# A change to a kernel

A Trainium2 kernel in raw Bass. Each change is traced through the code before it is run; then its result is given, and at the end why.

## The inputs

From the reference program:

~~~python
D_MODEL = 1024
BATCH = 1
SEQ = 512
DEPTH = 2
EPS = 1e-6
D_FF = 4 * D_MODEL
N_EVEN = (DEPTH + 1) // 2
N_ODD = DEPTH // 2
CHUNK = 128
BLOCK_Q = 128
REL_BUCKETS = 32
REL_MAX_DIST = 128
N_BIAS_HEADS = 8
SSD_D_INNER = D_MODEL
SSD_HEAD_DIM = 64
SSD_HEADS = SSD_D_INNER // SSD_HEAD_DIM
SSD_GROUPS = 4
SSD_STATE = 128
SSD_CONV = 4
SSD_CONV_CH = SSD_D_INNER + 2 * SSD_GROUPS * SSD_STATE
DIFF_HEADS = N_BIAS_HEADS
DIFF_HEAD_DIM = D_MODEL // (2 * DIFF_HEADS)
DIFF_QK = DIFF_HEADS * 2 * DIFF_HEAD_DIM
DIFF_V = DIFF_HEADS * 2 * DIFF_HEAD_DIM
EVEN_SPLITS = (SSD_D_INNER, SSD_CONV_CH, SSD_HEADS, DIFF_QK, DIFF_QK, DIFF_V)
EVEN_IN = sum(EVEN_SPLITS)
EVEN_MIX = SSD_D_INNER + DIFF_V
RET_HEADS = 4
RET_QK_DIM = 128
RET_V_DIM = 256
ROPE_BASE = 10000.0
SWA_HEADS = N_BIAS_HEADS
SWA_KV_HEADS = 2
SWA_HEAD_DIM = 64
WINDOW = 128
ODD_IN = sum(ODD_SPLITS)
ODD_MIX = RET_HEADS * RET_V_DIM + SWA_HEADS * SWA_HEAD_DIM
HEAD_DIM = 64
N_GDN = 6
N_NSA = 6
N_NSA_KV = 2
def setup_inputs(seed=0):
    out = dict(first_inputs(seed))
    for name, value in second_inputs(seed + 1).items():
        if name != "x":
            out[name + "_2"] = value
    return out
def setup_inputs(seed=0):
    import zlib
    import numpy as np
    out = dict(_drawn_inputs(seed))
    spreads = {}
    factors = {'e_conv_b': 5.192,
     'e_D': 8.0,
     'o_sinks': 8.0,
     'ln_mix_2': 6.505,
     'gdn_norm_2': 23.199,
     'nsa_pe_k_2': 8.0,
     'nsa_norm_2': 64.0,
     'sb_norm_2': 64.0,
     'ln_ffn_2': 8.0,
     'ln_ple_2': 64.0,
     'ple_norm_2': 184.601,
     'ln_final_2': 170.0,
     'nsa_pe_v_2': 8.0}
    for name, (base, spread) in spreads.items():
        noise = np.random.default_rng([zlib.crc32(name.encode()), seed]).standard_normal(out[name].shape)
        drawn = base * np.exp(spread * noise) if base else spread * noise
        out[name] = jnp.asarray(drawn.astype(out[name].dtype))
    for name, factor in factors.items():
        out[name] = (out[name] * factor).astype(out[name].dtype)
    return out
~~~

## The kernel

This version passes the check below. Parts that the changes do not touch are left out, as marked.

~~~python
from contextlib import ExitStack, contextmanager
import numpy as np
import concourse.bass as bass
from concourse import mybir
P = 128
F32 = mybir.dt.float32
F32R = mybir.dt.float32r
I32 = mybir.dt.int32
ACT = mybir.ActivationFunctionType
ALU = mybir.AluOpType
AX = mybir.AxisListType.X
D = 1024
DT = D // P
S = 512
TC = S // P
EPS = 1e-6
NEG = -1e30
COLS = 512
SLOTS = 2
# ... lines 20 to 37 left out
    for order, (program, begin, length) in enumerate(threads):
        waiting.append([begin, order, begin, length, program(eng)])
    while waiting:
        first = min(waiting, key=lambda thread: thread[:2])
# ... lines 42 to 47 left out
    def __init__(self, begin, length):
        self.begin, self.length = begin, length
        self.programs = {"sync": None, "tensor": None, "vector": None, "scalar": None, "gpsimd": None}
# ... lines 51 to 61 left out
    def __init__(self, k):
        self.k, self.nc = k, k.nc
        self.stack = ExitStack()
        self.held = []
        self.lanes = []
    def __enter__(self):
        return self
    def sbuf(self, name, shape):
        return self.stack.enter_context(self.k.sbuf(name, shape))
    def psum(self, name, shape):
        return self.stack.enter_context(self.k.psum(name, shape))
    def semaphores(self, lane, names):
        made = [self.stack.enter_context(self.nc.semaphore(f"{lane}_{name}")) for name in names.split()]
        self.held += made
        return made
    def lane(self, begin, length):
        self.lanes.append(Lane(begin, length))
        return self.lanes[-1]
# ... lines 80 to 86 left out
                def _(sp):
                    weave(sp, self.threads("sync"))
                @block.tensor
                def _(pe):
                    weave(pe, self.threads("tensor"))
                @block.vector
                def _(dve):
                    weave(dve, self.threads("vector"))
                @block.scalar
                def _(act):
                    weave(act, self.threads("scalar"))
                @block.gpsimd
                def _(pool):
                    weave(pool, self.threads("gpsimd"))
# ... lines 101 to 128 left out
    row, col = i[:, None] % HD, np.arange(HD)[None, :]
# ... lines 130 to 133 left out
    first = (row // 2 == col // 2)
# ... lines 135 to 141 left out
    def __init__(self, nc):
        self.nc = nc
        self.named = {}
        self.at = {}
# ... lines 146 to 148 left out
    def sbuf(self, name, shape, dtype=F32):
        return self.nc.sbuf_tensor(self.unique(name), shape, dtype)
# ... lines 151 to 153 left out
def split_input(k):
    with k.sbuf("h_hi", [P, DT, S]) as k.h_hi, k.sbuf("h_lo", [P, DT, S]) as k.h_lo:
        yield
def bias_window(rows, head, heads, at, width, n=S + P):
# ... lines 158 to 165 left out
    ring = flat[:, 0:8 * D].rearrange("p (u n) -> p u n", u=4)
    x_rows = flat[:, 8 * D:12 * D].rearrange("p (c n) -> p c n", c=TC)
    sq = flat[:, 12 * D:16 * D].rearrange("p (f n) -> p f n", f=DT)
    acc, rstd = scratch[:, 0:2 * D], scratch[:, 3 * D:3 * D + S]
    at = 2 * D
    vec_rows = scratch[:, at:at + 3 * P].rearrange("p (g n) -> p g n", g=3)
    at = 3 * D + S
    tab = scratch[0:REL_BUCKETS, at:at + HEADS + S]
    values, near = scratch[0:HEADS, at + 2 * S:at + 3 * S + P], scratch[0:HEADS, 6 * D:6 * D + BAND + P]
    at = 5 * D + S
# ... lines 176 to 191 left out
        banks = r.psum("opening_banks", [P, 8, S])
# ... lines 193 to 197 left out
        lane = r.lane(0.0, 1.0)
# ... lines 199 to 305 left out
def modulation_lane(k, r, lane, name, a, blocks, ring, acc, time_of, taken):
# ... lines 307 to 311 left out
    def _(sp):
        for n in range(CHUNKS):
            b, c = divmod(n, DT)
            s, part = blocks[b]
# ... lines 316 to 344 left out
        for (s, part), wait in zip(blocks, done):
# ... lines 346 to 352 left out
def shift_lane(k, r, lane, name, gain, shift, rstd, temp, split=True):
    nc = k.nc
    (scaled, hi_done, h_ready) = r.semaphores(name, "scaled hi_done h_ready")
    @lane.scalar
    def _(act):
        for f in range(DT):
            yield 0.8 + 1.4 * f
            act.wait_ge(scaled, f + 1)
            nc.scalar.activation(k.h_hi[:, f, :].bitcast(F32R), temp[:, f, :], ACT.Identity, bias=shift(f)).then_inc(hi_done, 1)
# ... lines 362 to 382 left out
def norm_into(k, gain, shift=None, whole=None):
# ... lines 384 to 391 left out
    ):
        hT = normed if whole is None else whole
# ... lines 394 to 408 left out
        def _(pe):
            for f in range(DT):
                pe.wait_ge(squared, f + 1)
                last = nc.tensor.matmul(stat[:, :], k.at["ones"], hT[:, f, :], start=(f == 0), stop=(f == DT - 1))
            last.then_inc(stat_done, 1)
        @block.vector
        def _(dve):
            dve.wait_ge(rstd_done, 1)
            for f in range(DT):
                nc.vector.scalar_tensor_tensor(hT[:, f, :], k.xT[:, f, :], gain(f), rstd[:, :],
                                               ALU.mult, ALU.mult).then_inc(scaled, 1)
            if whole is None:
                for f in range(DT):
                    dve.wait_ge(hi_done, f + 1)
                    keep_lo(nc, k.h_lo[:, f, :], hT[:, f, :], k.h_hi[:, f, :])
def inverse_root(k, act, out, log, total, scale, log_done, nth=1):
    nc = k.nc
    nc.scalar.activation(log, total, ACT.Ln, bias=k.at["eps"][0:log.shape[0], :], scale=scale).then_inc(log_done, 1)
    act.wait_ge(log_done, nth)
    return nc.scalar.activation(out, log, ACT.Exp, scale=-0.5)
def copy_out(nc, engine, dst, src, scale=None):
    if engine == "act":
        return nc.scalar.activation(dst, src, ACT.Copy, scale=1.0 if scale is None else scale)
# ... lines 432 to 435 left out
CONV = 4
XBC_T = 16
# ... lines 438 to 448 stand in the diff
        inverse_root(k, act, rstd, log_ms, stat, 1.0 / D, log_done).then_inc(rstd_done, 1)
        for f in range(DT):
            yield 0.6 + 0.04 * f
            act.wait_ge(scaled, f + 1)
            if shift is None:
                step = keep_hi(nc, k.h_hi[:, f, :], hT[:, f, :])
            else:
                step = nc.scalar.activation(k.h_hi[:, f, :].bitcast(F32R), hT[:, f, :], ACT.Identity, bias=shift(f))
            step.then_inc(hi_done, 1)
    @lane.tensor
# ... lines 459 to 469 stand in the diff
            yield 0.6 + 0.04 * f
            if f < DT:
                nc.vector.scalar_tensor_tensor(hT[:, f, :], k.xT[:, f, :], gain(f), rstd, ALU.mult, ALU.mult).then_inc(scaled, 1)
            if f:
                dve.wait_ge(hi_done, f)
# ... lines 475 to 479 left out
                step.then_inc(h_ready, 1)
    return h_ready
class Item:
    def __init__(self, kind, load, at, width, out, chunks=(), scale=None, tile=0, func=None, moving=None, ready=(), each=()):
        self.kind, self.load, self.at, self.width, self.out = kind, load, at, width, out
        self.chunks, self.scale, self.tile, self.func, self.moving, self.ready, self.each = chunks, scale, tile, func, moving, ready, each
# ... lines 486 to 492 stand in the diff
    widths = [sum(width for _, width in pieces) for pieces in ranges]
    n_parts = [-(-width // P) for width in widths]
    parts_before = [sum(n_parts[:n]) for n in range(len(ranges) + 1)]
# ... lines 496 to 499 left out
    (landed0, landed1, hi_done, lo_done, item_done, even_freed, odd_freed, tap_done, second_done, third_done, conv_done, silu_done,
     rows_out, feat_out) = r.semaphores(
        "items", "landed0 landed1 hi_done lo_done item_done even_freed odd_freed tap_done second_done third_done conv_done silu_done "
# ... lines 503 to 518 stand in the diff
    def view(m):
        item = items[m]
        if item.kind == "rows":
# ... lines 522 to 529 left out
    def leave(engine, m):
# ... lines 531 to 535 left out
        else:
            step = copy_out(nc, engine, item.out, view(m), item.scale)
        return step.then_inc(freed[m % 2], 1)
# ... lines 539 to 544 stand in the diff
            at = 0
            for col, width in pieces:
                sp.dma_start(ring[:, n % 2, :, at:at + width], views[n][:, :, bass.ds(col, width)]).then_inc(landed[n % 2], 16)
                at += width
    @lane.tensor
    def _(pe):
        for m, item in enumerate(items):
            yield item.begin
            if m >= 2:
                pe.wait_ge(freed[m % 2], m // 2)
# ... lines 555 to 585 left out
    def _(act):
        steps = [(split_time(part), 0, part) for part in range(len(parts))]
        for m, item in enumerate(items):
            end = item.begin + item.length
            if item.kind == "conv":
                steps += [(end, 2, m), (end + 3.0, 3, m)]
            elif owner(m) == "act":
                steps.append((end, 1, m))
        for time, what, n in in_order(steps):
# ... lines 595 to 601 stand in the diff
            elif what == 1:
                act.wait_ge(item_done, n + 1)
                leave("act", n)
            elif what == 2:
                act.wait_ge(item_done, n + 1)
                nc.scalar.activation(items[n].out, banks[:, n % 2, :], ACT.Copy, scale=tap(items[n].tile, 3)).then_inc(tap_done, 1)
            else:
# ... lines 609 to 613 left out
                step.then_inc(silu_done, 1)
    @lane.vector
    def _(dve):
        steps = [(split_time(part) + 0.1, 0, part) for part in range(len(parts))]
        for m, item in enumerate(items):
            end = item.begin + item.length
# ... lines 620 to 643 left out
def ssd_steps_lane(k, r, early, lane, a, decays, rows, tmp, dt_t, stat, dt_ready):
    nc = k.nc
    H = SSD_HEADS
# ... lines 647 to 649 left out
    (rows_in, turn_done, step, neg_a, d_copied, exp_done, log_done, exact_done, dt_done, sum_done, steps_ready) = r.semaphores(
        "steps", "rows_in turn_done step neg_a d_copied exp_done log_done exact_done dt_done sum_done steps_ready")
# ... lines 652 to 656 left out
    def _(sp):
        for i, name in enumerate(("e_dt_bias", "e_A_log", "e_D")):
            sp.dma_start(rows[:, i, :], a[name][0].partition_broadcast(P)).then_inc(rows_in, 16)
        yield 0.0
# ... lines 661 to 717 left out
def scan_lane(k, r, lane, xbc, z, decays, scratch, banks, waits, ROUND):
    nc = k.nc
    H, G, R, N = SSD_HEADS, SSD_G, SSD_HEADS // SSD_G, SSD_HEADS * SSD_P
    dt, dt_a, eacs, to_end, total = (decays[:, i, :] for i in range(5))
    x_rows, x_dt, x_end, y, state = (scratch[:, i * N:(i + 1) * N].rearrange("p (h d) -> p h d", h=H) for i in range(5))
    at = 5 * N
# ... lines 724 to 782 left out
                nc.tensor.matmul(banks[:, 4 + g % 2, :], k.at["after"], steps[:, g % 2, :, :], start=True, stop=True).then_inc(seg_done, 1)
# ... lines 784 to 897 left out
HEADS = 8
# ... lines 899 to 910 left out
    bias = r.sbuf("diff_bias", [P, 2, S])
    neg_max, sums, weight = (r.sbuf(name, [P, DEEP_D, 2]) for name in ("diff_max", "diff_sums", "diff_weight"))
    sq, rstd = r.sbuf("diff_sq", [P, S]), r.sbuf("diff_rstd", [P, S])
    logits, turned, out_ps, stat = banks[:, 0:2, :], banks[:, 2, :], banks[:, 3:5, :], banks[:, 5, :]
    (bias_in0, bias_in1, logit_done, shifted, exp_done, recip_done, lam_done, scaled, mixed, turn_done, turn_out, pv_done, sq_done,
     stat_done, log_done, rstd_done, head_done) = r.semaphores(
# ... lines 917 to 1046 left out
class Block:
    def __init__(self, kind, source, tiles, width=COLS, rows=False, evac=None, moving=None, ready=None, pieces=1, gap=0.0, after=None, conv=None, owner=None):
        self.kind, self.source, self.tiles, self.width, self.rows = kind, source, tiles, width, rows
        self.evac, self.moving, self.ready, self.pieces, self.gap, self.after, self.conv = evac, moving, ready, pieces, gap, after, conv
# ... lines 1051 to 1054 left out
        self.begin, self.owner = 0.0, owner
        self.frees = []
        self.leaves = []
    def part(self, x, q):
        if self.kind == "down":
            return x[:, 0:self.tiles * D].rearrange("p (c n) -> p c n", n=D)[:, :, 2 * P * q:2 * P * (q + 1)]
        return x[:, 0:self.tiles * self.width].rearrange("p (c n) -> p c n", n=self.width)[:, 2 * q:2 * q + 2, :]
    def held(self, x, q):
        if self.kind == "down":
# ... lines 1064 to 1074 stand in the diff
        self.landed = (self.landed0, self.landed1)
        self.n_used = 0
        at = begin
        before = 0
# ... lines 1079 to 1084 left out
        self.end = at
# ... lines 1086 to 1094 left out
        before = self.holder(n, q)
# ... lines 1096 to 1098 left out
def weights_lane(ch, lane):
    k, blocks = ch.k, ch.blocks
    nc = k.nc
    @lane.sync
    def _(sp):
        for n, b in enumerate(blocks):
# ... lines 1105 to 1113 left out
            width = whole.shape[2] // b.pieces
# ... lines 1115 to 1131 left out
    def _(dve):
        for n, b in enumerate(blocks):
            for q in range(b.quarters):
                yield ch.split_time(n, q) + 1.1
                dve.wait_ge(ch.hi_done, b.before + q + 1)
                keep_lo(nc, b.held(ch.w_lo, q), ch.raw(n, q), b.held(ch.w_hi, q)).then_inc(ch.lo_done, 1)
def up_lane(ch, lane, name, numbers, first_set, finish_dst=None, owner=None, hooks={}):
    k, nc, out = ch.k, ch.k.nc, ch.out
    blocks = [ch.blocks[n] for n in numbers]
    conv = [b for b in blocks if b.conv is not None]
    (bank_done, act_freed, dve_freed, tap_done, second_done, silu_done, finished, sums_done, sums_out) = ch.r.semaphores(
        name, "bank_done act_freed dve_freed tap_done second_done silu_done finished sums_done sums_out")
    hook_order = sorted(hooks)
    if conv:
        acc = ch.acc
# ... lines 1147 to 1168 left out
    def _(pe):
        for i, b in enumerate(blocks):
            for q in range(b.quarters):
                hi, lo = b.held(ch.w_hi, q), b.held(ch.w_lo, q)
                for j in range(b.js):
# ... lines 1174 to 1192 left out
                    for e in range(2):
# ... lines 1194 to 1198 left out
                        w_hi, w_lo = hi[:, e, :], lo[:, e, :]
# ... lines 1200 to 1270 left out
    blocks = [ch.blocks[n] for n in numbers]
# ... lines 1272 to 1304 left out
    def _(act):
        for i, b in enumerate(blocks):
            yield slot_time(i)
            for wait in source_ready(i) + slots(i)[2]:
                act.wait_ge(*wait)
            keep_hi(nc, slots(i)[0][:, 0:b.tiles, :], source_of(i)).then_inc(m_hi_done, 1)
    @lane.vector
    def _(dve):
        for i, b in enumerate(blocks):
            yield slot_time(i) + (1.9 if i else 1.8)
            dve.wait_ge(m_hi_done, i + 1)
            keep_lo(nc, slots(i)[1][:, 0:b.tiles, :], source_of(i), slots(i)[0][:, 0:b.tiles, :]).then_inc(m_lo_done, 1)
    return y_done
def residual_lane(ch, lane, name, last, y_done, temp, post=None, partial=None):
    k, nc, out = ch.k, ch.k.nc, ch.out
    T0, group = last.begin + last.length, last.quarter / 2
    (added, pool_added, y0_kept, squared, stat_done, log_done, rstd_done, built) = ch.r.semaphores(
        name, "added pool_added y0_kept squared stat_done log_done rstd_done built")
# ... lines 1323 to 1326 left out
        def _(dve):
            for f in range(DT):
                yield y_end(f) + 0.2
                dve.wait_ge(y_done, f + 1)
                nc.vector.tensor_tensor(k.xT[:, f, :], out[:, f, :], k.xT[:, f, :], ALU.add).then_inc(added, 1)
# ... lines 1332 to 1364 left out
    def _(pool):
        for f in on_pool:
            yield built_time(f) + 0.8
            pool.wait_ge(built, f + 1)
            nc.gpsimd.tensor_tensor(k.xT[:, f, :], k.xT[:, f, :], temp[:, f, :], ALU.add).then_inc(pool_added, 1)
# ... lines 1370 to 1382 left out
    def _(pe):
        for f in range(DT):
            yield y_end(f) + 2.0
            pe.wait_ge(squared, f + 1)
            total = nc.tensor.matmul(out[:, 0, :], k.at["ones"], temp[:, f, :], start=(f == 0), stop=(f == DT - 1))
        total.then_inc(stat_done, 1)
    return ready, [built_time(f) + (2.2 if f in on_pool else 1.9) for f in range(DT)]
def chain_norm_lane(ch, lane, name, added, times, temp, stat, gain, shift=None):
    k, nc = ch.k, ch.k.nc
    T1 = times[-1] + 2.4
    (squared, stat_done, log_done, rstd_done, scaled, hi_done, h_ready) = ch.r.semaphores(
        name, "squared stat_done log_done rstd_done scaled hi_done h_ready")
# ... lines 1395 to 1418 left out
        for _ in range(WARM):
# ... lines 1420 to 1438 left out
def even_mixer(k, a, tiles):
# ... lines 1440 to 1442 left out
    with k.sbuf("lam_cols", [P, 2]) as lam_cols, nc.semaphore("bias_kept") as bias_kept:
# ... lines 1444 to 1450 left out
def even_scan(k, a, xbc, qT, kT, scratch):
    nc = k.nc
    w = a["e_w_in"][0]
    with Region(k) as r:
# ... lines 1455 to 1458 left out
        ring = r.sbuf("ring", [P, SLOTS, DT, P])
        w_hi, w_lo = r.sbuf("w_hi", [P, DT, 4 * P]), r.sbuf("w_lo", [P, DT, 4 * P])
        item_banks, banks = r.psum("item_banks", [P, 2, S]), r.psum("scan_banks", [P, 6, S])
        k_flat = kT.rearrange("p f n -> p (f n)")
        mod_ring, mod_acc = k_flat[:, 0:2 * D].rearrange("p (u n) -> p u n", u=2), k_flat[:, 2 * D:4 * D].rearrange("p (u n) -> p u n", u=2)
        BEGIN, PACE = 7.5, 4.1
        blocks = [(0, 2), (1, 0), (1, 1), (1, 2), (2, 0), (2, 1)]
# ... lines 1466 to 1469 left out
        items = [Item("rows", 2 * t, 0, 2 * P, z[:, c:c + 2, t * 2 * P:(t + 1) * 2 * P], (c, c + 1), func=ACT.Silu)
                 for t in range(4) for c in (0, 2)]
# ... lines 1472 to 1477 left out
        at, placed = BEGIN, []
# ... lines 1479 to 1486 left out
        items = placed
        scan_from = items.index(last_conv) + 1
        h_ready = shift_lane(k, r, r.lane(0.0, 1.0), "input", lambda f: k.pre_gain[:, 0, f:f + 1], lambda f: k.mod[:, f:f + 1],
                             scratch[:, 3 * D:3 * D + S], qT)
        freed, silu_done, _ = items_lane(k, r, r.lane(0.0, 1.0), w, ranges, items, h_ready, ring, w_hi, w_lo, item_banks,
                                         lambda j, i: k.vec[:, 64 + 16 * i + j:64 + 16 * i + j + 1],
                                         bias=lambda j: k.vec[:, P + 96 + j:P + 97 + j], quick=True)
        taken += [left(freed, m) for m, item in enumerate(items) if item.kind == "sums"]
        gains_lane(k, r.lane([item for item in items if item.kind == "sums"][-1].begin + 4.0, 0.0), blocks, taken)
# ... lines 1496 to 1498 left out
        begin = items[scan_from].begin + 3.6
        settle = r.lane(begin - 0.1, 0.0)
        ROUND = 34.0
# ... lines 1502 to 1504 left out
        def _(act):
            nc.scalar.preload_act_table_set(EXP_LN_SET)
            yield 0.0
# ... lines 1508 to 1511 left out
        ring = r.sbuf("ring", [P, SLOTS, DT, P])
        w_hi, w_lo = r.sbuf("w_hi", [P, DT, 4 * P]), r.sbuf("w_lo", [P, DT, 4 * P])
        item_banks, banks = r.psum("item_banks", [P, 2, S]), r.psum("diff_banks", [P, 6, S])
# ... lines 1515 to 1518 left out
        outs = [Item("feat", HEADS + f, 0, P, ssd[:, f, :], each=[(ssd_lo, c + 1) for c in range(DT)] if f == 0 else ()) for f in range(DT)]
        items, at = values + outs, 6.0
# ... lines 1521 to 1525 left out
        freed, _, item_done = items_lane(k, r, r.lane(0.0, 1.0), sources, ranges, items, None, ring, w_hi, w_lo, item_banks, quick=True)
# ... lines 1527 to 1529 left out
        def _(act):
            act.wait_ge(item_done, v_last + 1)
            for f in range(DT):
                yield 1.3 * f
                keep_hi(nc, k.h_hi[:, f, :], ssd[:, f, :]).then_inc(ssd_hi, 1)
        @split.vector
        def _(dve):
            for f in range(DT):
                yield 0.8 + 1.3 * f
                dve.wait_ge(ssd_hi, f + 1)
                keep_lo(nc, k.h_lo[:, f, :], ssd[:, f, :], k.h_hi[:, f, :]).then_inc(ssd_lo, 1)
# ... lines 1541 to 1565 left out
    def _(pe):
        for j in range(2 * RET_H):
            yield STEP_T * j
            if j >= 2:
                pe.wait_ge(cross_done, j - 1)
            nc.tensor.matmul(banks[:, j % 2, :], k.at["swap_128"], qkT[:, j, :], start=True, stop=True).then_inc(swap_done, 1)
    @lane.gpsimd
    def _(pool):
        for j in range(2 * RET_H):
            yield STEP_T * j + 1.0
            pool.wait_ge(swap_done, j + 1)
            nc.gpsimd.tensor_tensor(qkT[:, j, :], qkT[:, j, :], cos, ALU.mult).then_inc(cos_done, 1)
# ... lines 1578 to 1600 left out
    out, sq, rstd = r.sbuf("ret_out", [P, 2, 2 * H, P]), r.sbuf("ret_sq", [P, 2 * H, P]), r.sbuf("ret_rstd", [P, H, P])
# ... lines 1602 to 1749 left out
        first = max(s - 1, 0)
# ... lines 1751 to 1754 left out
    def _(sp):
        yield -1.0
        sp.dma_start(band[:, 0:2, :], bias_window(k.window_rows, 0, 2, 0, BAND, BAND + P)).then_inc(first_in, 16)
        sp.dma_start(sinks[:, :], a["o_sinks"][0].partition_broadcast(P)).then_inc(sinks_in, 16)
        sp.dma_start(band[:, 2:HEADS, :], bias_window(k.window_rows, 2, HEADS - 2, 0, BAND, BAND + P)).then_inc(band_in, 16)
# ... lines 1760 to 1861 left out
    def _(pool):
        yield 0.0
        pool.wait_ge(sinks_in, 16)
        nc.gpsimd.tensor_scalar(neg_sinks[:, :], sinks[:, :], -1.0, None, ALU.mult).then_inc(sinks_turned, 1)
# ... lines 1866 to 1869 left out
        banks = r.psum("odd_banks", [P, 8, S])
        table = r.sbuf("ret_table", [P, 2 * RET_H * P + RET_H])
        table_in, = r.semaphores("odd", "table_in")
        load = r.lane(0.0, 1.0)
        @load.sync
        def _(sp):
            yield 0.0
            sp.dma_start(table[:, :], a["ret_table"][:, 2 * S:]).then_inc(table_in, 16)
# ... lines 1878 to 1880 left out
def up_source(w, cols, width=COLS):
# ... lines 1882 to 1903 left out
def mlp_blocks(k, a, layer, hidden, gap):
    nc = k.nc
    def up(t):
        def dst(j):
            return hidden[:, 4 * t + j, :]
        return Block("up", up_source(a["mlp_w1"][layer], [t * COLS]), DT, evac=relu_of(nc, dst), moving=(k.h_hi, k.h_lo), gap=gap if t == 0 else 0.0,
                     after=lambda j: nc.gpsimd.tensor_tensor(dst(j), dst(j), dst(j), ALU.mult))
    ups = [up(t) for t in range(8)]
    downs, firsts = down_blocks(a["mlp_w2"][layer], MLP_SIZES, 0.5)
    return ups, downs, firsts
MLP_SIZES = (2, 4, 4, 4, 4, 4, 4, 4, 2)
# ... lines 1915 to 1917 left out
    return down_lane(ch, lane, name, [b.number for b in blocks],
                     lambda i: (*halves[i % 2], [blocks[i - 2].frees[3]] if i >= 2 else []),
                     lambda i: tiles[:, 4 * i:4 * i + 4, :], lambda i: [], lambda f: [])
# ... lines 1921 to 1930 left out
def even_tail(k, a, tiles, kv_dup, sv_turned, sv_rows):
    nc = k.nc
    w_in = a["o_w_in"][0]
    temp = tiles[:, DT:2 * DT, :]
# ... lines 1935 to 1945 left out
    with Region(k) as r:
        spare = (r.sbuf("spare_hi", [P, 2, S]), r.sbuf("spare_lo", [P, 2, S]))
        outs, _ = down_blocks(a["e_w_out"][0][D:2 * D], (4, 4))
        ups, downs, firsts = mlp_blocks(k, a, 0, tiles, 19.0)
# ... lines 1950 to 1963 left out
        h_ready = chain_norm_lane(ch, r.lane(0.0, 1.0), "mlp_in", added, times, temp, ch.out[:, 0, :],
# ... lines 1965 to 1974 left out
        mlp_done = hidden_down(ch, r.lane(0.0, 1.0), "mlp_down", k, ups, downs, firsts, tiles, spare, finished)
# ... lines 1976 to 1983 left out
        def _(sp):
            sp.wait_ge(mlp_done, DT)
            sp.dma_start(tiles[:, 24:26, :], a["ret_table"][:, 0:2 * S].rearrange("p (f n) -> p f n", f=2)).then_inc(turns_in, 16)
            sp.wait_ge(turns_in, 16)
            yield 1.0
        @closing.scalar
        def _(act):
            nc.scalar.preload_act_table_set(EXP_LN_SET)
            yield 1.0
# ... lines 1993 to 2000 left out
        def _(dve):
            dve.wait_ge(sv_done, 1)
            nc.vector.tensor_copy(sv_rows, ch.out[:, 3, :].rearrange("p (c n) -> p c n", c=TC))
            yield 1.0
def odd_tail(k, a, tiles):
    with Region(k) as r:
        spare = (r.sbuf("spare_hi", [P, 2, S]), r.sbuf("spare_lo", [P, 2, S]))
        temp = tiles[:, 0:DT, :]
        outs, _ = down_blocks(a["o_w_out"][0], (4, 4, 4))
        ups, downs, firsts = mlp_blocks(k, a, 1, tiles, 19.0)
# ... lines 2011 to 2014 left out
        h_ready = chain_norm_lane(ch, r.lane(0.0, 1.0), "mlp_in", added, times, temp, ch.out[:, 0, :],
                                  lambda f: k.pre_gain[:, 3, f:f + 1], lambda f: k.mod[:, 72 + f:72 + f + 1])
        ups[0].ready = lambda c: [(h_ready, c + 1)]
        finished, *_ = up_lane(ch, r.lane(0.0, 1.0), "mlp_up", [b.number for b in ups], 1)
        mlp_done = hidden_down(ch, r.lane(0.0, 1.0), "mlp_down", k, ups, downs, firsts, tiles, spare, finished)
# ... lines 2020 to 2025 stand in the diff
CMP_LEN, CMP_STRIDE = 32, 16
N_CMP = (S - CMP_LEN) // CMP_STRIDE + 1
V_MIX, V_GCONV, V_FFN, V_PLE, V_PLEN, V_PEK, V_PEV, V_GN, V_NN, V_SN, V_FIN, V_FCONV = 0, 8, 44, 52, 60, 68, 84, 100, 101, 102, 103, 111
W_GDN, W_AB, W_NQ, W_KC, W_KW, W_GATE, W_SQ, W_SV = 0, 1536, 1548, 1932, 2444, 2700, 2718, 3230
def layer_of(ap, l):
    names = " ".join(f"d{i}" for i in range(len(ap.shape) - 1))
    first, *rest = names.split()
    return ap[bass.ds(l, 1)].rearrange(f"a {names} -> (a {first}) {' '.join(rest)}".rstrip())
# ... lines 2034 to 2055 left out
    def _(sp):
        for n, (g, at, count, col, width, src) in enumerate(rows):
            yield BEGIN + 2.0 * n
            sp.dma_start(k.vec_rows[at:at + count, g, col:col + width], src).then_inc(rows_in, 16)
    @lane.tensor
    def _(pe):
        yield BEGIN + 120.0
        pe.wait_ge(rows_in, 16 * len(rows))
# ... lines 2064 to 2077 left out
    def _(dve):
        dve.wait_ge(vec_turned, 1)
        nc.vector.tensor_copy(k.vec2[:, 0:sum(used)], bank[:, 0:sum(used)]).then_inc(vec_out, 1)
        dve.wait_ge(vec_out, 1)
        yield 0.0
    @lane.scalar
    def _(act):
        yield 10.0
        act.wait_ge(vec_out, 1)
# ... lines 2087 to 2108 left out
    def _(pe):
        yield BEGIN + 150.0
        pe.wait_ge(kept, 16)
# ... lines 2112 to 2147 left out
    def _(act):
        yield BEGIN + 52.0
        act.wait_ge(step, 12)
        nc.scalar.activation(table[:, 1, :], ang, ACT.Sin).then_inc(sin_done, 1)
        nc.scalar.activation(table[:, 0, :], turns, ACT.Sin).then_inc(cos_done, 1)
        nc.scalar.preload_act_table_set(EXP_LN_SET)
# ... lines 2154 to 2612 left out
    def _(dve):
        for j, (x, gain, _, _) in enumerate(tiles):
            yield share(j + 1.3)
            dve.wait_ge(rstd_done, j + 1)
            nc.vector.scalar_tensor_tensor(x, x, gain, rstd[:, j % 2, :], ALU.mult, ALU.mult).then_inc(normed, 1)
# ... lines 2618 to 2666 left out
        def _(sp):
            yield 0.0
            sp.wait_ge(pairs_done, 1)
            sp.dma_start(first_part_of(tiles), down_source(layer_of(a["w_out_2"], l), 0, 4)(0)).then_inc(next_in, 16)
        @ahead.tensor
        def _(pe):
            yield 1.0
            pe.wait_ge(next_in, 16)
        gate = r.lane(22.5, 1.0)
        @gate.scalar
        def _(act):
            nc.scalar.activation(gz[:, :, :], gz[:, :, :], ACT.Silu).then_inc(gate_done, 1)
            nc.scalar.preload_act_table_set(EXP_LN_SET)
            yield 0.0
# ... lines 2681 to 2693 left out
    def _(sp):
        sp.dma_start(rows[:, 0, :], layer_of(a["gdn_dt_bias_2"], l).partition_broadcast(P)).then_inc(rows_in, 16)
        sp.dma_start(rows[:, 1, :], layer_of(a["gdn_a_log_2"], l).partition_broadcast(P)).then_inc(rows_in, 16)
        yield 0.0
# ... lines 2698 to 2732 left out
    def _(pe):
        yield 0.5
        pe.wait_ge(step, 4)
        nc.tensor.matmul(sums[:, 0:n], k.at["upto_64"], g, start=True, stop=True)
        nc.tensor.matmul(sums[:, n:2 * n], k.at["after_64"], g, start=True, stop=True).then_inc(sum_done, 1)
# ... lines 2738 to 2774 left out
def delta_lane(k, r, lane, qkv, g, beta, beta_eg, to_end, mixT, scratch, state, banks, steps_ready, normed, silu_done, ROUND):
    nc = k.nc
    H, T, LEVELS = N_GDN, GDN_T, 5
# ... lines 2778 to 3078 left out
def rotary_lane(k, r, lane, tiles, pairs_of, crossed, banks, ready, stat_free):
# ... lines 3080 to 3102 left out
    def _(pool):
        for j in range(n):
            yield (j + 0.1) / steps
            pool.wait_ge(swap_done, j + 1)
            nc.gpsimd.tensor_tensor(tiles[j], tiles[j], k.cos, ALU.mult).then_inc(cos_done, 1)
# ... lines 3108 to 3119 left out
    def _(act):
        for j, (_, dst) in enumerate(pairs_of):
# ... lines 3122 to 3127 stand in the diff
    w = layer_of(a["w_in_2"], l)
    with ExitStack() as ctx:
# ... lines 3130 to 3148 stand in the diff
        items += [Item("conv", 1 + j // 2, j % 2 * P, P, qkv[:, j, :], tile=j) for j in range(3 * GDN_T)]
        items += [Item("feat", 1 + j // 2, j % 2 * P, P, gz[:, j - 3 * GDN_T, :]) for j in range(3 * GDN_T, 4 * GDN_T)]
# ... lines 3151 to 3154 left out
        BEGIN, DELTA, ROUND = 18.0, 94.0, 28.0
# ... lines 3156 to 3159 left out
        with mixing as r:
# ... lines 3161 to 3164 left out
            ring = r.sbuf("ring", [P, SLOTS, DT, 2 * P + 30])
            w_hi, w_lo = r.sbuf("w_hi", [P, DT, 3 * P]), r.sbuf("w_lo", [P, DT, 3 * P])
            item_banks, stat_banks, delta_banks = r.psum("item_banks", [P, 2, S]), r.psum("stat_banks", [P, 2, S]), r.psum("delta_banks", [P, 4, S])
            def scratch(first, count=1):
                width = N_GDN * HD
# ... lines 3170 to 3173 left out
            const_in, = r.semaphores("tables", "const_in")
            @tables.sync
            def _(sp):
                sp.dma_start(const2[:, :], a["const2"]).then_inc(const_in, 16)
                sp.dma_start(table[:, :, :], k.turn_rows).then_inc(const_in, 16)
                yield 0.0
            @tables.tensor
            def _(pe):
                pe.wait_ge(const_in, 32)
                yield 0.0
            @tables.vector
            def _(dve):
                dve.wait_ge(const_in, 32)
                yield 0.0
            @tables.gpsimd
# ... lines 3189 to 3198 stand in the diff
            conv_end = items[12].begin + items[12].length
            normed = key_norm_lane(k, r, r.lane(conv_end + 3.5, 9.0),
                                   [(qkv[:, t, :], HD ** -0.5 if t < GDN_T else 1.0) for t in range(2 * GDN_T)], silu_done,
# ... lines 3202 to 3207 left out
def first_part_of(tiles):
    return tiles[:, 14:16, :].rearrange("p f n -> p (f n)").rearrange("p (c n) -> p c n", c=4)
def layer_tail(k, a, l, tiles):
    nc = k.nc
    K = 2
# ... lines 3213 to 3219 stand in the diff
        (p_in, turn_done, p_hi_done, p_ready, p_step, p_total, p_stat, p_log, p_rstd, p_normed, gate_out) = r.semaphores(
            "ple", "p_in turn_done p_hi_done p_ready p_step p_total p_stat p_log p_rstd p_normed gate_out")
# ... lines 3222 to 3226 left out
        outs, _ = down_blocks(layer_of(a["w_out_2"], l), (4, 4))
        convs = [Block("up", up_source(w_up, [t * 2 * P, FF_T * P + t * 2 * P]), DT, moving=(k.h_hi, k.h_lo), pieces=2, conv=taps(t),
                       gap=0.0 if t else 8.0) for t in range(FF_T // 2)]
        ples = [Block("up", up_source(w_ple, [t * COLS]), K, moving=(p_hi, p_lo), ready=lambda c: [(p_ready, c + 1)],
                      evac=lambda e, j, ps, t=t: copy_out(nc, e, pn[:, 4 * t + j, :], ps)) for t in range(2)]
# ... lines 3232 to 3238 stand in the diff
        y_done = down_lane(ch, r.lane(0.0, 1.0), "mix_out", [b.number for b in outs], lambda i: (*halves[i], []),
                           lambda i: tiles[:, 4 * i:4 * i + 4, :], lambda i: [], lambda f: [(p_ready, f - 5)] if f >= 6 else [])
        added, times = residual_lane(ch, r.lane(0.0, 1.0), "mix_add", outs[-1], y_done, temp)
        h_ready = chain_norm_lane(ch, r.lane(0.0, 1.0), "ffn_in", added, times, temp, ch.out[:, 0, :], lambda f: k.vec2[:, V_FFN + f:V_FFN + f + 1])
        convs[0].ready = lambda c: [(h_ready, c + 1)]
        finished, *_ = up_lane(ch, r.lane(0.0, 1.0), "ffn_up", [b.number for b in ups], 1, lambda t, j: tiles[:, 2 * t + j, :])
        ffn_done = hidden_down(ch, r.lane(0.0, 1.0), "ffn_down", k, ups, downs, firsts, tiles, (p_hi, p_lo), finished, [ples[1].frees[0]])
# ... lines 3246 to 3252 left out
        x_done, = r.semaphores("closing", "x_done")
        @opening.sync
        def _(sp):
            yield ch.blocks[0].begin - 49.5
            sp.dma_start(p_rows, layer_of(a["p_2"], l)[0].rearrange("(c p) n -> p c n", p=P)).then_inc(p_in, 16)
# ... lines 3258 to 3266 left out
        def _(act):
            for f in range(K):
                yield ch.blocks[0].begin + 9.5 + 1.2 * f
                act.wait_ge(turn_done, f + 1)
                keep_hi(nc, p_hi[:, f, :], ch.out[:, 6 + f, :]).then_inc(p_hi_done, 1)
        @opening.vector
        def _(dve):
            for f in range(K):
                yield ch.blocks[0].begin + 10.8 + 1.2 * f
                dve.wait_ge(p_hi_done, f + 1)
                keep_lo(nc, p_lo[:, f, :], ch.out[:, 6 + f, :], p_hi[:, f, :]).then_inc(p_ready, 1)
# ... lines 3278 to 3295 left out
        def _(pe):
            yield stat_time - 1.0
            pe.wait_ge(p_step, 2 * DT - 1)
            pe.wait_ge(*ffn_added[1])
            nc.tensor.matmul(ch.out[:, 1, :], k.at["ones"], ch.y0, start=True, stop=True).then_inc(p_stat, 1)
        @total.scalar
        def _(act):
            yield after_norm
            act.wait_ge(p_stat, 1)
            inverse_root(k, act, ch.y0, ch.y0, ch.out[:, 1, :], 1.0 / D, p_log).then_inc(p_rstd, 1)
# ... lines 3306 to 3314 left out
        def _(dve):
            for f in range(DT):
# ... lines 3317 to 3320 left out
                nc.vector.tensor_tensor(temp[:, f, :], temp[:, f, :], pn[:, f, :], ALU.mult).then_inc(gate_out, 1)
                dve.wait_ge(gate_out, f + 1)
                nc.vector.tensor_tensor(k.xT[:, f, :], k.xT[:, f, :], temp[:, f, :], ALU.add).then_inc(x_done, 1)
        @closing.scalar
        def _(act):
            yield ch.end + 5.0
# ... lines 3327 to 3332 stand in the diff
    nc, r = k.nc, ch.r
    HALF = D // 2
    y_rows = tiles[:, 0:2 * TC, :].rearrange("p f n -> p (f n)").rearrange("p (c n) -> p c n", c=TC)
    gain = tiles[:, 2 * TC:2 * TC + 2, :].rearrange("p f n -> p (f n)")
    parts, total, log, rstd = r.sbuf("out_parts", [P, 2, TC]), r.sbuf("out_sum", [P, TC]), r.sbuf("out_log", [P, TC]), r.sbuf("out_rstd", [P, TC])
    (gain_in, turn_done, squared, sum_done, log_done, rstd_done, out_done, stored) = r.semaphores(
# ... lines 3339 to 3344 left out
    def _(sp):
        yield -40.0
        sp.wait_ge(*hidden_used)
# ... lines 3348 to 3363 left out
    def _(act):
        for h in range(2):
            for c in range(TC):
# ... lines 3367 to 3370 left out
                nc.scalar.activation(by_tile(ch.rstd), turned(c, h), ACT.Square, accum_out=parts[:, h, c:c + 1]).then_inc(squared, 1)
        yield 17.0
        act.wait_ge(sum_done, 1)
        inverse_root(k, act, rstd[:, :], log[:, :], total[:, :], 1.0 / D, log_done).then_inc(rstd_done, 1)
    @lane.vector
    def _(dve):
        yield 16.0
        dve.wait_ge(squared, 2 * TC)
# ... lines 3379 to 3382 left out
        for c in range(TC):
            for h in range(2):
                at = slice(h * HALF, (h + 1) * HALF)
                nc.vector.scalar_tensor_tensor(by_tile(y_rows[:, c, at]), turned(c, h), rstd[:, c:c + 1], by_tile(gain[:, at]), ALU.mult, ALU.mult).then_inc(out_done, 1)
def place(k, buf, arrays):
    at = 0
# ... lines 3389 to 3395 stand in the diff
        k.vec = sb("vec", [P, 2 * P + 1])
        k.c_act = sb("c_act", [P, DT])[:, :]
        k.mod = sb("mod", [P, 96])
# ... lines 3399 to 3413 stand in the diff
def build(nc, a):
    k = Kit(nc)
    with ExitStack() as ctx:
        def sb(name, shape):
            return ctx.enter_context(k.sbuf(name, shape))
        k.const = sb("const_sb", list(a["const"].shape))
# ... lines 3420 to 3428 stand in the diff
       "nsa_pe_v_2", "nsa_cmp_k_w1_2", "nsa_cmp_k_w2_2", "nsa_cmp_v_w1_2", "nsa_cmp_v_w2_2", "nsa_norm_2", "sb_norm_2",
       "w_out_2", "ln_ffn_2", "w_up_2", "ffn_conv_2", "w_down_2", "ln_ple_2", "w_ple_gate_2", "w_ple_2", "ple_norm_2",
# ... lines 3431 to 3449 left out
~~~

## The check

Each version is built for the chip and then run in the instruction-level simulator with its race detector on. The run must end, and the outputs must be finite and agree with the reference within bounds. A version can fail by a data race, a semaphore race, a deadlock, NaN or inf, wrong values, a read of memory that it has not written, or a refusal by the build. The simulator fills memory that was never written with NaN and refuses most reads of bytes that still belong to an earlier tile. The race detector takes semaphore waits and drains, with what follows from them, as order. Queue order serves between TensorE's matmuls and transposes, except in the row-tile case below; on another engine it does not order a compute instruction's write after an earlier compute instruction's read, whatever the distance. It also counts as data races, when nothing orders them, two engines on one PSUM bank and 32-partition quadrant, reads included; two matmuls from different row tiles of one tiling mode into one bank and quadrant; and two Pool instructions in which different Q7 cores both read or both write the same 16 partitions, the cores being counted from each operand's start partition. A wait on an engine's compute instruction covers its earlier compute instructions. Most reads of SBUF or PSUM bytes last written under another tensor's name are refused, padding included.

## Change 1, to the kernel above

~~~diff
--- before.py
+++ after.py
@@ -438,11 +438,11 @@
 E_Z, E_XBC, E_DT, E_Q, E_K, E_V = 0, 1024, 3072, 3088, 4112, 5136
 def norm_lane(k, r, lane, gain, hT, log_ms, rstd, stat, shift=None):
     nc = k.nc
-    (squared, stat_done, log_done, rstd_done, scaled, hi_done, h_ready) = r.semaphores(
-        "input", "squared stat_done log_done rstd_done scaled hi_done h_ready")
+    (squared, odd_squared, stat_done, log_done, rstd_done, scaled, hi_done, h_ready) = r.semaphores(
+        "input", "squared odd_squared stat_done log_done rstd_done scaled hi_done h_ready")
     @lane.scalar
     def _(act):
-        for f in range(DT):
+        for f in range(0, DT, 2):
             nc.scalar.activation(hT[:, f, :], k.xT[:, f, :], ACT.Square).then_inc(squared, 1)
         yield 0.45
         act.wait_ge(stat_done, 1)
@@ -459,11 +459,13 @@
     def _(pe):
         yield 0.1
         for f in range(DT):
-            pe.wait_ge(squared, f + 1)
+            pe.wait_ge((squared, odd_squared)[f % 2], f // 2 + 1)
             last = nc.tensor.matmul(stat, k.at["ones"], hT[:, f, :], start=(f == 0), stop=(f == DT - 1))
         last.then_inc(stat_done, 1)
     @lane.vector
     def _(dve):
+        for f in range(1, DT, 2):
+            nc.vector.tensor_tensor(hT[:, f, :], k.xT[:, f, :], k.xT[:, f, :], ALU.mult).then_inc(odd_squared, 1)
         yield 0.55
         dve.wait_ge(rstd_done, 1)
         for f in range(DT + 1):
@@ -486,7 +488,7 @@
         self.begin, self.length = 0.0, 0.0
 def left(freed, m):
     return freed[m % 2], m // 2 + 1
-def items_lane(k, r, lane, w, ranges, items, h_ready, ring, w_hi, w_lo, banks, tap=None, bias=None, quick=False, first=0.5):
+def items_lane(k, r, lane, w, ranges, items, h_ready, ring, w_hi, w_lo, banks, tap=None, bias=None, quick=False, first=0.5, firsts_at=None, held=None):
     nc = k.nc
     views = [x.rearrange("(k p) n -> p k n", p=P) for x in (w if isinstance(w, list) else [w] * len(ranges))]
     HELD = w_hi.shape[2] // P
@@ -503,16 +505,19 @@
         "rows_out feat_out")
     landed, freed = (landed0, landed1), (even_freed, odd_freed)
     def arrived(n):
-        return 16 * sum(len(pieces) for pieces in ranges[n % 2:n + 1:2])
+        return 16 * sum(len(pieces) for pieces in ranges[n % 2 if held is None else n % 2 or 2:n + 1:2])
     def slot(part):
         n, j = parts[part]
         at = part % HELD * P
         return slice(at, at + min(P, widths[n] - j * P))
     def source(part):
         n, j = parts[part]
-        return ring[:, n % 2, :, j * P:min(j * P + P, widths[n])]
+        load = held if n == 0 and held is not None else ring[:, n % 2, :, :]
+        return load[:, :, j * P:min(j * P + P, widths[n])]
     def split_time(part):
         if part < HELD:
+            if firsts_at is not None:
+                return firsts_at[part]
             return first + part if part < 2 or not quick else first + 3.5 + 2.0 * part
         before = items[users[part - HELD][-1]]
         return before.begin + before.length + 0.3
@@ -539,6 +544,8 @@
     @lane.sync
     def _(sp):
         for n, pieces in enumerate(ranges):
+            if n == 0 and held is not None:
+                continue
             yield 0.0 if n < 2 else split_time(parts_before[n - 1] - 1) + 1.2 if quick else items[users[parts_before[n - 1]][0]].begin
             if n >= 2:
                 sp.wait_ge(lo_done, parts_before[n - 1])
@@ -595,7 +602,8 @@
             yield time
             if what == 0:
                 load, j = parts[n]
-                act.wait_ge(landed[load % 2], arrived(load))
+                if load or held is None:
+                    act.wait_ge(landed[load % 2], arrived(load))
                 if n >= HELD:
                     act.wait_ge(item_done, users[n - HELD][-1] + 1)
                 keep_hi(nc, w_hi[:, :, slot(n)], source(n)).then_inc(hi_done, 1)
@@ -1064,11 +1072,12 @@
             return x[:, QUARTER * q:QUARTER * q + self.tiles * 2 * P].rearrange("p (c n) -> p c n", c=self.tiles)
         return x[:, QUARTER * q:QUARTER * q + 2 * self.width].rearrange("p (c n) -> p c n", c=2)
 class Chain:
-    def __init__(self, k, r, blocks, begin, first_part=None):
+    def __init__(self, k, r, blocks, begin, first_part=None, y0=None):
         self.k, self.r, self.blocks, self.first_part = k, r, blocks, first_part
         self.ring = r.sbuf("ring", [P, SLOTS, 4 * QUARTER])
         self.w_hi, self.w_lo = r.sbuf("w_hi", [P, 4 * QUARTER]), r.sbuf("w_lo", [P, 4 * QUARTER])
-        self.rstd, self.y0 = (r.sbuf(name, [P, S])[:, :] for name in ("rstd", "y0"))
+        self.rstd = r.sbuf("rstd", [P, S])[:, :]
+        self.y0 = r.sbuf("y0", [P, S])[:, :] if y0 is None else y0
         self.out = r.psum("out", [P, 8, S])
         (*self.first, self.landed0, self.landed1, self.hi_done, self.lo_done, self.used) = r.semaphores(
             "w", "first0 first1 first2 first3 landed0 landed1 hi_done lo_done used")
@@ -2020,6 +2029,7 @@
         residual_lane(ch, r.lane(0.0, 1.0), "mlp_post", downs[-1], mlp_done, temp, lambda f: k.post_gain[:, 3, f:f + 1])
         rotary_tables_lane(k, r, r.lane(0.0, 1.0), a, ups[3].begin)
         fetch_vectors_lane(k, r, r.lane(0.0, 1.0), a, 0, downs[2].begin)
+        first_load_lane(k, r, r.lane(ch.end - 2.0, 14.0), a, 0, tiles, (mlp_done, 1))
 N_GDN, N_NSA, N_SB, HD = 6, 6, 4, 64
 GDN_T, NSA_T, SB_T = N_GDN // 2, N_NSA // 2, N_SB // 2
 FF_T = 22
@@ -3122,6 +3132,27 @@
             yield (n + j + 1) / steps
             act.wait_ge(turn_done, j + 1)
             nc.scalar.activation(dst, banks[:, j % 2, :], ACT.Copy).then_inc(turn_out, 1)
+def columns_of(tiles, at, count, width):
+    return tiles[:, at:at + count, :].rearrange("p f n -> p (f n)")[:, 0:width]
+FIRST_LOAD = [(W_KC + 3 * P, P), (W_KW + P, P), (W_AB, 12), (W_GATE, 18)]
+def first_load_of(tiles):
+    width = sum(width for _, width in FIRST_LOAD)
+    return columns_of(tiles, 8, 5, DT * width).rearrange("p (k n) -> p k n", k=DT)
+def first_load_lane(k, r, lane, a, l, tiles, hidden_used):
+    held, w = first_load_of(tiles), layer_of(a["w_in_2"], l).rearrange("(k p) n -> p k n", p=P)
+    load_in, = r.semaphores("first_load", "load_in")
+    @lane.sync
+    def _(sp):
+        yield 0.0
+        sp.wait_ge(*hidden_used)
+        at = 0
+        for col, width in FIRST_LOAD:
+            sp.dma_start(held[:, :, at:at + width], w[:, :, bass.ds(col, width)]).then_inc(load_in, 16)
+            at += width
+    @lane.tensor
+    def _(pe):
+        yield 1.0
+        pe.wait_ge(load_in, 16 * len(FIRST_LOAD))
 def second_mixer(k, a, l, tiles, gain):
     nc = k.nc
     mixT, gz, nq, kv, kv_turned = (tiles[:, at:at + n, :] for at, n in ((0, DT), (8, GDN_T), (11, NSA_T), (14, 4), (18, 4)))
@@ -3130,19 +3161,19 @@
         def sb(name, shape):
             return ctx.enter_context(k.sbuf(name, shape))
         ctx.enter_context(split_input(k))
-        const2 = sb("const2_sb", list(a["const2"].shape))
+        const2 = columns_of(tiles, 22, 5, a["const2"].shape[1])
         place(k, const2, second_constants())
         mixing = Region(k)
-        by_token = sb("by_token", [P, TC, 2 * P + 30])
+        by_token = columns_of(tiles, 29, 3, TC * (2 * P + 30)).rearrange("p (c n) -> p c n", c=TC)
         vs_rows, vw_rows, ab = by_token[:, :, 0:P], by_token[:, :, P:2 * P], by_token[:, :, 2 * P:]
-        sq, sk, sv_rows = sb("sb_q", [P, SB_T, S]), sb("sb_k", [P, SB_T, S]), sb("sb_v", [P, TC, N_SB * HD])
+        sq, sk, sv_rows = sb("sb_q", [P, SB_T, S]), sb("sb_k", [P, SB_T, S]), columns_of(tiles, 27, 2, TC * N_SB * HD).rearrange("p (c n) -> p c n", c=TC)
         cols = sb("gdn_cols", [P, 4, TC * N_GDN])
         gates = sb("nsa_gates", [P, TC, 3 * N_NSA])
         g, beta, beta_eg, to_end = (cols[:, i, :] for i in range(4))
         kc2, vc2, ks2, kw2 = ((kv[:, j, :], kv_turned[:, j, :]) for j in range(4))
         qkv, table = mixing.sbuf("gdn_qkv", [P, 3 * GDN_T, S]), mixing.sbuf("turn_table", [P, 2, S])
         k.cos, k.sin = table[:, 0, :], table[:, 1, :]
-        ranges = [[(W_KC + 3 * P, P), (W_KW + P, P), (W_AB, 12), (W_GATE, 18)]]
+        ranges = [FIRST_LOAD]
         ranges += [[(W_GDN + t * 2 * P, 2 * P)] for t in range(2 * GDN_T)]
         ranges += [[(W_NQ, 2 * P)], [(W_NQ + 2 * P, P), (W_KC, P)], [(W_KC + P, 2 * P)], [(W_KW, P)]]
         items = [Item("rows", 0, 0, 2 * P + 30, by_token[:, c:c + 1, :], (c,)) for c in range(TC)]
@@ -3189,10 +3220,10 @@
             def _(pool):
                 pool.wait_ge(const_in, 32)
                 yield 0.0
-            norm = r.lane(0.0, BEGIN)
+            norm = r.lane(0.0, 2.0)
             turn_vectors_lane(k, r, r.lane(0.0, 1.0), stat_banks[:, 1, :])
             h_ready = norm_lane(k, r, norm, gain, qkv[:, 0:DT, :], kv_turned[:, 0, :], kv_turned[:, 1, :], stat_banks[:, 0, :])
-            freed, silu_done, _ = items_lane(k, r, r.lane(0.0, 1.0), w, ranges, items, h_ready, ring, w_hi, w_lo, item_banks,
+            freed, silu_done, _ = items_lane(k, r, r.lane(0.0, 1.0), w, ranges, items, h_ready, ring, w_hi, w_lo, item_banks, firsts_at=(0.5, 0.94, 0.96), held=first_load_of(tiles), tap=
                                           lambda j, i: k.vec2[:, V_GCONV + 9 * i + j:V_GCONV + 9 * i + j + 1])
             steps_ready = gdn_steps_lane(k, r, r.lane(-1.0, 0.0), r.lane(32.0, 5.0), a, l, ab, g, beta, beta_eg, to_end, gates[:, :, :], step_rows, step_tmp,
                                          stat_banks[:, 1, :], freed)
@@ -3213,7 +3244,7 @@
     w_up, w_down, w_gate, w_ple = (layer_of(a[name], l) for name in ("w_up_2", "w_down_2", "w_ple_gate_2", "w_ple_2"))
     with Region(k) as r:
         r.stack.enter_context(split_input(k))
-        acc, pn = r.sbuf("temp", [P, DT, S]), r.sbuf("ple", [P, DT, S])
+        acc, pn = r.sbuf("temp", [P, DT, S]), tiles[:, FF_T:FF_T + DT, :]
         p_hi, p_lo = r.sbuf("spare_hi", [P, K, S]), r.sbuf("spare_lo", [P, K, S])
         temp = acc[:, :, :]
         p_rows = acc[:, 0:2, :].rearrange("p f n -> p (f n)").rearrange("p (c n) -> p c n", c=TC)
@@ -3232,7 +3263,7 @@
         ups = convs[:3] + ples + convs[3:]
         downs, firsts = down_blocks(w_down, FFN_SIZES, 2.0)
         gates = [Block("up", up_source(w_gate, [t * COLS]), DT, moving=(k.h_hi, k.h_lo), evac=sigmoid(t), gap=0.0 if t else 8.0) for t in range(2)]
-        ch = Chain(k, r, outs + ups + downs + gates, 12.0, first_part_of(tiles))
+        ch = Chain(k, r, outs + ups + downs + gates, 12.0, first_part_of(tiles), tiles[:, 30, :])
         ch.acc = acc[:, :, :].rearrange("p (u j) n -> p u j n", u=2)
         weights_lane(ch, r.lane(0.0, 1.0))
         halves = halves_of(k)
@@ -3327,6 +3358,7 @@
             nc.scalar.preload_act_table_set(EXP_LN_SET)
         if l == 0:
             fetch_vectors_lane(k, r, r.lane(0.0, 1.0), a, 1, downs[1].begin)
+            first_load_lane(k, r, r.lane(gates[1].begin - 20.0, 60.0), a, 1, tiles, (ffn_done, DT))
         else:
             output_lane(k, ch, r.lane(ch.end, 1.0), a, tiles, (ffn_done, DT), x_done)
 def output_lane(k, ch, lane, a, tiles, hidden_used, x_done):
@@ -3389,7 +3421,7 @@
     for name, array in arrays.items():
         k.at[name] = buf[:, at:at + array.shape[1]]
         at += array.shape[1]
-def first_blocks(k, a):
+def first_blocks(k, a, tiles):
     with ExitStack() as ctx:
         def sb(name, shape):
             return ctx.enter_context(k.sbuf(name, shape))
@@ -3399,15 +3431,14 @@
         k.pre_gain = sb("pre_gain", [P, 4, DT])
         k.post_gain = sb("post_gain", [P, 4, DT])
         k.ssd_d = sb("ssd_d", [P, SSD_HEADS])[:, :]
-        tiles = sb("tiles", [P, 32, S])
         even_mixer(k, a, tiles)
         with k.sbuf("sk_dup", [P, 2, S]) as sk_dup, k.sbuf("sv_rows", [P, TC, P]) as sv_rows:
             with k.sbuf("sv_turned", [P, S]) as sv_turned:
                 even_tail(k, a, tiles, sk_dup, sv_turned[:, :], sv_rows[:, :, :])
             odd_mixer(k, a, tiles, sk_dup, sv_rows)
         odd_tail(k, a, tiles)
-def second_blocks(k, a):
-    with k.sbuf("vec2", [P, V_FCONV + 3 * 2 * FF_T]) as k.vec2, k.sbuf("tiles2", [P, FF_T, S]) as tiles:
+def second_blocks(k, a, tiles):
+    with k.sbuf("vec2", [P, V_FCONV + 3 * 2 * FF_T]) as k.vec2:
         for l in range(2):
             second_mixer(k, a, l, tiles, lambda f: k.vec2[:, V_MIX + f:V_MIX + f + 1])
             layer_tail(k, a, l, tiles)
@@ -3420,9 +3451,10 @@
         place(k, k.const, constants())
         k.vec_rows = sb("vec_rows", [P, 3, P])
         k.xT = sb("xT", [P, DT, S])
+        tiles = sb("tiles", [P, 32, S])
         with split_input(k):
-            first_blocks(k, a)
-        second_blocks(k, a)
+            first_blocks(k, a, tiles)
+        second_blocks(k, a, tiles)
 INS = ["x", "c", "rel_bias", "norm_gains", "mod_w", "mod_b", "mlp_w1", "mlp_w2", "e_w_in", "e_conv_w", "e_conv_b",
        "e_dt_bias", "e_A_log", "e_D", "e_ssd_norm", "e_lambda", "e_diff_norm", "e_w_out", "o_w_in", "o_sinks", "o_w_out",
        "p_2", "positions_2", "ln_mix_2", "w_in_2", "gdn_conv_2", "gdn_a_log_2", "gdn_dt_bias_2", "gdn_norm_2", "nsa_pe_k_2",
~~~

### Trace

1. Hunks in order.
 - `norm_lane`: adds `odd_squared`; ACT squares f = 0,2,4,6 and DVE squares f = 1,3,5,7 into `hT` (`qkv[:, 0:8]`). PE picks the semaphore by parity.
 - `items_lane`: adds `firsts_at` and `held`; `arrived`, `source`, `split_time`, the sync loop and the ACT landing wait change for load 0.
 - `Chain`: `y0` may be passed in.
 - `odd_tail` and `layer_tail` (l = 0): a `first_load_lane` fills tiles 8 to 12, with semaphore `load_in`.
 - `second_mixer`: `const2` goes to tiles 22–26, `sv_rows` to 27–28, `by_token` to 29–31; norm lane length becomes 2.0.
 - `layer_tail`: `pn` goes to tiles 22–29, `y0` to tile 30.
 - `build`: one `tiles` buffer of 32 for both halves.

2. Squares. PE takes f = 0 with `squared >= 1`, f = 1 with `odd_squared >= 1`, f = 4 with `squared >= 3`, f = 7 with `odd_squared >= 4`. Each semaphore ends at 4, with a single incrementing engine. Does DVE overwrite `hT` too early? Its scaled writes follow `dve.wait_ge(rstd_done, 1)`; that follows ACT's Ln, which follows `stat_done` on the last matmul, which waited for all eight squares. That chain also orders DVE's second write over its own odd squares. The `tensor_tensor` operands are SBUF fp32, the same `xT` slice twice, so the start quadrants agree and the Vector page's two-input hazard does not arise.

3. Weave order with the shorter norm lane. ACT: squares at 0, split 0 at 0.5, statistic at 0.45·2 = 0.9, splits 1 and 2 at 0.94 and 0.96, normalised halves from 1.2 in steps of 0.08. DVE: odd squares at 0, low parts at 0.6, 1.04, 1.06, `rstd_done` at 1.1, scaling from 1.2. Is there a cycle? DVE's low part 1 needs ACT split 1, which sits behind `stat_done`; PE needs only squares, which DVE issued at its start. None.
 The gain is read by DVE from `vec2`, and `turn_vectors_lane` has DVE wait `vec_out` before its `yield 0.0`, at time 0. ACT's own `vec_out` wait is at 10, now after the norm; ACT's norm work uses no gain and `shift` is None, so it does not need that wait. PE enters the norm at 0.2, after the turning thread's start at 0; those transpose lines are left out.

4. Load 0 held. Widths 128 + 128 + 12 + 18 = 286, three parts; `HELD` is 3·128/128 = 3, so `firsts_at` has exactly the entries needed. `arrived(1)` is `ranges[1:2:2]`, 16. `arrived(2)`: `n % 2 or 2` gives 2, `ranges[2:3:2]`, 16. For load 8 it is `ranges[2:9:2]`, all even loads but the first. Load 9 is `[(W_NQ + 2 * P, P), (W_KC, P)]` or its neighbour; piece counts are summed, so two-piece loads count 32. Load 0 is skipped by `continue`, hence never counted. For n = 2 SP waits `lo_done >= parts_before[1]` = 3, which DVE reaches without any DMA from this lane.
 `tap=` on one line followed by the lambda on the next is a proper keyword, with nothing positional behind it.

5. Who writes tiles 8–12 before ACT reads them? `columns_of(tiles, 8, 5, 8·286 = 2288)` fits 2560 columns. The DMAs run in the preceding region, four pieces × 16 = 64, and `pe.wait_ge(load_in, 16 * len(FIRST_LOAD))` asks for all 64 inside that region. The full count is what the DMA page requires for landed data. ACT then reads in the next region. The region's closing lines are left out; the existing `next_in` thread hands `first_part_of(tiles)` over in this same form, so visibility rests on the join at the region's end.

6. Are the bytes free when the DMA starts? In `odd_tail` the gate is `(mlp_done, 1)`, not DT. In the down pass hidden tiles are read only by the splits: ACT `keep_hi` with `m_hi_done`, DVE `keep_lo` with `m_lo_done`; the products read the halves. The first finished output sums over the last block's tiles, so it needs that block's halves, and a wait on an engine's compute instruction covers its earlier compute instructions. One increment therefore covers every hidden read, though the exact PE lines are left out. `temp` is tiles 0–7, disjoint. In `layer_tail` the gate is `(ffn_done, DT)`, stronger still.

7. Can SP's new wait block something needed for it? In `odd_tail` it stands at `ch.end - 2.0`, after every weight load; PE's wait is 14 later. In `layer_tail` it stands at `gates[1].begin - 20.0`. Down weights were issued before it, and `gates[0]` has gap 8 after them. Only gate loads could queue behind it, and `ffn_done` does not need those. PE's wait is 60 later, past gate work. No cycle.

8. When are tiles 8–12 overwritten in the mixer? `gz` is 8–10, `nq` 11–13. An output copy waits `item_done` of a matmul that needed its own weight part, later than part 2; DVE low parts complete in order, and each follows ACT's high part. So both reads of load 0 precede. `log_ms` and `rstd` are tiles 18 and 19, disjoint.

9. Other placements. `by_token`: 4·286 = 1144 of 1536 columns. `sv_rows`: 4·256 = 1024, exactly two tiles. `const2`: up to 2560 columns, its true width unseen. `mixT`, `gz`, `nq`, `kv`, `kv_turned` end at tile 21. In `layer_tail` hidden uses 0–21, `pn` 22–29, `y0` 30; `output_lane` uses 0–9 only. All is one tensor's name, so no stale-name read appears; each is written before use.

10. Space in `layer_tail`, bytes per partition. `vec_rows` 1536, `xT` 16384, `tiles` 65536, `vec2` 243·4 = 972, `h_hi`/`h_lo` 32768, `acc` 16384, spares 8192, `ring` 2·4·QUARTER·4 = 32768 with QUARTER 1024 as `held` implies, `w_hi`/`w_lo` 32768, `rstd` 2048: 209356. The Trainium skill's SBUF page gives about 208 KiB usable. That leaves about 3,500 for `const_sb` and small pieces. The previous version was 2048 smaller (45056 + 16384 + 2048 against 65536). The constants' width is left out, so the total cannot be closed; moving `y0` into tile 30 keeps the growth to 2 KiB. In `second_mixer` growth is 20480 less 4576, 4096 and the old `const2`, small if that is near five tiles.

11. Weighing. Semaphore counts, slot reuse and queue order close. The open points are the SBUF total and the width of `const2`, neither contradicted by a printed line. The riskiest new access is the DMA into tiles 8–12 behind `(mlp_done, 1)`; the last block's `m_lo_done` before the first finished output closes it, and `pe.wait_ge(load_in, 64)` closes the reader's side. The forecast is a pass, with a build refusal for space as the main alternative.

Verdict before the run: it passes the check (chance of passing: 77 in 100).

### Result

The version passed the check. It also gave the right result on a Trainium2 chip.

## Why change 1 passed

A near version failed with a data race:

~~~text
RaceCondition: Single-core race (core 0)
WRITE(tiles) without proper synchronization with prior op READ(gdn_qkv) which is PE instruction #6968, but this WRITE is only synchronized with PE instructions through #6963. The current op is SDMA packets on HWDGE queue of SP (qSPDynamicHW) engines 0,1,2,3,4,5,6,7,8,9,10,11,12,13,14,15 (#258 on engine 0).
Prior Instruction I-12799 :  PE Matmult wait:S[input_odd_squared]>=1 out=[dt.float32@stat_banks_set:[[1024, 128], [1, 512]]] in=[dt.float32@gdn_qkv_set+512:[[4608, 128], [1, 512]], dt.float32@const_sb_set+128:[[643, 128], [1, 128]]] start_tensor_calc=False stop_tensor_calc=False tile_size=(128, 128) tile_position=(0, 0) 
[cut]
~~~

From that version to this one:

~~~diff
--- before.py
+++ after.py
@@ -3452,5 +3452,6 @@
         k.vec_rows = sb("vec_rows", [P, 3, P])
         k.xT = sb("xT", [P, DT, S])
-        with k.sbuf("tiles", [P, 32, S]) as tiles, split_input(k):
+        tiles = sb("tiles", [P, 32, S])
+        with split_input(k):
             first_blocks(k, a, tiles)
         second_blocks(k, a, tiles)
~~~

The easiest place to break was the lifetime of `tiles`. After the change both halves use that buffer: `second_blocks(k, a, tiles)` runs after `first_blocks`, and `second_mixer` places `const2`, `sv_rows` and `by_token` in it. The line that keeps this right is `tiles = sb("tiles", [P, 32, S])`, because `sb` enters the buffer into `build`'s `ExitStack`. It therefore stays allocated through both calls, and `gdn_qkv` must take other bytes.

The near version wrote `with k.sbuf("tiles", [P, 32, S]) as tiles, split_input(k):` around `first_blocks` alone, so the buffer was released before `second_blocks` used it. `gdn_qkv` could then be given the same bytes. The message shows this overlap: a `WRITE(tiles)` by a DMA on SP's queue against a `READ(gdn_qkv)`, the matmul that waits on `input_odd_squared` and reads at offset 512, which is f = 1. The write is ordered only through PE instruction #6963 and the read is #6968. The message does not name the DMA's line; it is likely `sp.dma_start(const2[:, :], a["const2"])`. With separate bytes that pair needs no order. The rule is the code's context-manager scope, confirmed by the message.

The trace in hindsight. The forecast was right, but the trace never tested how long `tiles` lives. Step 9 comes nearest, with "All is one tensor's name", and does not close it by `sb` and the `ExitStack`. Step 2 closes the squares soundly.

Step 4's "or its neighbour" is loose: the two-piece load is 8, and load 9 is `[(W_KC + P, 2 * P)]`.

Step 10's 209356 bytes recounts. The message's row step of 643 makes `const_sb` 2572 bytes, 211928 together, about 900 below the roughly 212,800 usable, before the small pieces. The pass settles that the space and `const2` fit.

Steps 5, 6, 7 and 10 rest partly on left-out lines: the region's close, the PE waits, the times and the constants.

To carry over. When a buffer is hoisted so that a later phase can reuse it, check that the context holding it stays open through the last phase that uses it; otherwise a later tensor can be allocated over bytes still being written under the old name.
